# A change to a kernel

A Trainium2 kernel in Tile for eight cores. Each change is traced through the code before it is run; then its result is given, and at the end why.

## The inputs

From the reference program:

~~~python
D_MODEL = 1024
BATCH = 1
SEQ = 512
DEPTH = 2
GRID_W = 64
CTX_LEN = 256
N_MIXERS = 2
NORM_EPS = 1e-6
ATTN_HEADS = 16
ATTN_KV_HEADS = 4
HEAD_DIM = D_MODEL // ATTN_HEADS
ATTN_GROUP = ATTN_HEADS // ATTN_KV_HEADS
Q_WIDTH = ATTN_HEADS * HEAD_DIM
KV_WIDTH = ATTN_KV_HEADS * HEAD_DIM
QKV_WIDTH = Q_WIDTH + 2 * KV_WIDTH
AXIS_DIM = HEAD_DIM // 2
ROPE_THETA = 10000.0
Q_BLOCK = 128
HGRN_WIDTH = D_MODEL
HGRN_EXPAND = 128
HGRN_HEADS = HGRN_WIDTH // HGRN_EXPAND
HGRN_DK = HGRN_EXPAND
HGRN_DV = HGRN_WIDTH // HGRN_HEADS
HGRN_CHUNK = 64
FFN_HIDDEN = ((8 * D_MODEL // 3 + 255) // 256) * 256
N_ATTN_LAYERS = (DEPTH + 1) // 2
N_HGRN_LAYERS = DEPTH // 2
kernel_name = 'hybrid_gqa_hgrn2_adaln_prefix_dit'
_drawn_inputs = setup_float32
def setup_float32(seed: int = 0) -> dict:
    key = jax.random.key(0)
    ks = jax.random.split(key, 19)
    D = D_MODEL
    def nrm(k, shape, scale):
        return jax.random.normal(k, shape, jnp.float32) * scale
    return {
        'x': nrm(ks[0], (BATCH, SEQ, D), 1.0),
        'c': nrm(ks[1], (BATCH, D), 1.0),
        'ctx': nrm(ks[2], (BATCH, CTX_LEN, D), 1.0),
        'c_ctx': nrm(ks[3], (D,), 1.0),
        'ada_w': nrm(ks[4], (DEPTH, D, 6 * D), 0.5 * D ** -0.5),
        'ada_b': nrm(ks[5], (DEPTH, 6 * D), 0.02),
        'norm_mix_w': 1.0 + nrm(ks[6], (DEPTH, D), 0.05),
        'norm_ffn_w': 1.0 + nrm(ks[7], (DEPTH, D), 0.05),
        'attn_w_qkv': nrm(ks[8], (N_ATTN_LAYERS, D, QKV_WIDTH), D ** -0.5),
        'attn_q_norm': 1.0 + nrm(ks[9], (N_ATTN_LAYERS, HEAD_DIM), 0.05),
        'attn_k_norm': 1.0 + nrm(ks[10], (N_ATTN_LAYERS, HEAD_DIM), 0.05),
        'attn_w_o': nrm(ks[11], (N_ATTN_LAYERS, Q_WIDTH, D), Q_WIDTH ** -0.5),
        'hgrn_w_in': nrm(ks[12], (N_HGRN_LAYERS, D, 5 * HGRN_WIDTH), D ** -0.5),
        'hgrn_lb_logits': nrm(ks[13], (DEPTH, HGRN_WIDTH), 0.5),
        'hgrn_out_norm': 1.0 + nrm(ks[14], (N_HGRN_LAYERS, HGRN_WIDTH), 0.05),
        'hgrn_w_o': nrm(ks[15], (N_HGRN_LAYERS, HGRN_WIDTH, D), HGRN_WIDTH ** -0.5),
        'ffn_w_in': nrm(ks[16], (DEPTH, D, 2 * FFN_HIDDEN), D ** -0.5),
        'ffn_w_out': nrm(ks[17], (DEPTH, FFN_HIDDEN, D), FFN_HIDDEN ** -0.5),
        'final_norm_w': 1.0 + nrm(ks[18], (D,), 0.05),
    }
def setup_float32(seed=0):
    import zlib
    import numpy as np
    out = dict(_drawn_inputs(seed))
    spreads = {}
    factors = {'ctx': 3.822,
     'norm_mix_w': 3.68,
     'attn_q_norm': 8.0,
     'attn_k_norm': 8.0,
     'hgrn_out_norm': 7.002,
     'norm_ffn_w': 3.188}
    for name, (base, spread) in spreads.items():
        noise = np.random.default_rng([zlib.crc32(name.encode()), seed]).standard_normal(out[name].shape)
        drawn = base * np.exp(spread * noise) if base else spread * noise
        out[name] = __import__('jax').numpy.asarray(drawn.astype(out[name].dtype))
    for name, factor in factors.items():
        out[name] = (out[name] * factor).astype(out[name].dtype)
    return out
def setup_inputs():
    return {k: jnp.asarray(v).astype(jnp.bfloat16) for k, v in setup_float32(0).items()}
~~~

## The kernel

This version passes the check below. Parts that the changes do not touch are left out, as marked.

~~~python
import ml_dtypes
import numpy as np
import concourse.bass as bass
from concourse import mybir
BF = mybir.dt.bfloat16
F32 = mybir.dt.float32
FR = mybir.dt.float32r
U16 = mybir.dt.uint16
AF = mybir.ActivationFunctionType
OP = mybir.AluOpType
AX = mybir.AxisListType
G8 = [list(range(8))]
S8 = ("core_a", "core_b", "hbm")
EPS = 1e-6
# ... lines 15 to 25 left out
def _rope_tables():
    n, gw, ad = 512, 64, 32
# ... lines 28 to 35 left out
def kernel(tc, ins, outs):
    nc = tc.nc
    V, A, P, T, S = nc.vector, nc.scalar, nc.gpsimd, nc.tensor, nc.sync
# ... lines 39 to 50 left out
    with es:
        W = es.enter_context(tc.sbuf_pool(name="w", bufs=1))
        K = es.enter_context(tc.sbuf_pool(name="k", bufs=1))
        X = es.enter_context(tc.sbuf_pool(name="x", bufs=2))
        PS = es.enter_context(tc.psum_pool(name="ps", bufs=4))
        PB = es.enter_context(tc.psum_pool(name="pb", bufs=2))
        def wt(shape, dt=BF, name=None, tag=None):
            return W.tile(shape, dt, name=name, tag=tag or name)
        def psb(name="mm"):
            return PS.tile([128, 512], F32, tag="mm", name=name)
# ... lines 61 to 64 left out
        h2_all, h3_all, fin_all, r1, o1_all = h1_all, h1_all, h1_all, r0, o0_all
        every = mod_all + o0_all + h1_all + r0
        order = contextlib.ExitStack()
# ... lines 68 to 71 left out
        def gather(dst, src):
            sem = next(sem_iter)
            n = cc.remote_dma_broadcast_einops(dst[:], src, remote_sem=sem, repeat="R p f -> S p R f")
            cc.wait_inc(sem, n, acquire=[dst[:]])
        def alltoall(dst, src):
            sem = next(sem_iter)
            n = cc.remote_dma_broadcast_einops(dst[:], src, remote_sem=sem, rearrange="R p S f -> S p R f")
            cc.wait_inc(sem, n, acquire=[dst[:]])
# ... lines 80 to 85 left out
        A.dma_start(out=vrow1[0:8, :], in_=ins["c"][0, :].rearrange("(c p) -> c p", p=128))
        A.dma_start(out=vrow1[8:16, :], in_=ins["c_ctx"][:].rearrange("(c p) -> c p", p=128))
        identb = wt([128, 128], BF, "identb")
# ... lines 89 to 97 left out
        A.dma_start(out=vrow[32:44, :], in_=ins["ada_b"][:, :].rearrange("l (c p) -> (l c) p", p=128))
        P.dma_start(out=vrow[0:16, :], in_=ins["norm_mix_w"][:, :].rearrange("l (c p) -> (l c) p", p=128))
        P.dma_start(out=vrow[16:32, :], in_=ins["norm_ffn_w"][:, :].rearrange("l (c p) -> (l c) p", p=128))
        A.dma_start(out=vrow[44:52, :], in_=ins["hgrn_out_norm"][0, :].rearrange("(c p) -> c p", p=128))
        P.dma_start(out=vrow[52:60, :], in_=ins["final_norm_w"][:].rearrange("(c p) -> c p", p=128))
        P.dma_start(out=vrow[60:62, :], in_=ins["hgrn_lb_logits"][:, :])
# ... lines 104 to 106 left out
        def load_x(i):
            t = X.tile([128, D], BF, tag="t2k", bufs=7, name=f"x{i}")
            if i >= 2:
                V.tensor_copy(t[0:1, 0:1], mine0[0][0:1, 0, 0:1])
            src = ins["ctx"][0, i * 128:(i + 1) * 128, :] if i < 2 else ins["x"][0, (i - 2) * 128:(i - 1) * 128, :]
# ... lines 112 to 125 left out
        const = wt([128, 512], F32, "const")
# ... lines 127 to 130 left out
        P.dma_start(out=qkw[:, 0, :], in_=ins["attn_q_norm"][0:1, :].partition_broadcast(128))
        P.dma_start(out=qkw[:, 1, :], in_=ins["attn_k_norm"][0:1, :].partition_broadcast(128))
        identr = wt([128, 128], FR, "identr")
        wz = wt([128, 512], BF, "wz")
        V.memset(wz[:], 0.0)
        def warm(n):
            ps = psb("ps_warm")
            for _ in range(n):
                T.matmul(ps[:], identb[:], wz[:], start=True, stop=True)
        wo0 = wt([128, 8, 128], BF, "wo0")
        hwi = wt([128, 8, 5, 128], BF, "hwi")
        wo1 = wt([128, 8, 128], BF, "wo1")
        fwi = [wt([128, 8, 2, 352], BF, "fwi0")]
        fwo = [wt([128, 3, D], BF, f"fwo{l}") for l in range(2)]
        masks = wt([128, 2, 512], U16, "masks")
        def hold(tile_ap, src_ap):
            P.tensor_copy(tile_ap, src_ap)
        def load_ffn(l):
            for au in range(2):
                S.dma_start(
                    out=fwi[l][:, :, au, :],
                    in_=ins["ffn_w_in"][l, :, bass.ds(pid * 352 + au * 2816, 352)].rearrange("(c p) n -> p c n", p=128),
                )
            S.dma_start(out=fwo[l][:, 0:2, :], in_=ins["ffn_w_out"][l, 0:256, :].rearrange("(c p) n -> p c n", p=128))
            S.dma_start(out=fwo[l][0:96, 2, :], in_=ins["ffn_w_out"][l, 256:352, :])
# ... lines 156 to 168 left out
        onesb = wt([128, 128], BF, "onesb")
        P.memset(onesb[:], 1.0)
        mhalf = wt([128, 8], F32, "mhalf")
# ... lines 172 to 184 left out
        sc = wt([128, 8, 2, 2], BF, "silu_c")
# ... lines 186 to 199 left out
        def mod_stage(l):
# ... lines 201 to 206 left out
            psv = ps[:, 0:24].rearrange("p (j x l) -> p j x l", x=2, l=2)
# ... lines 208 to 277 left out
        ps = psb("ps_b4")
# ... lines 279 to 288 left out
        bbc = wt([128, 2, 256], F32, "bbc")
        A.copy(bbc[:].rearrange("p n c -> p (n c)"), psb_[:])
# ... lines 291 to 293 left out
        qT = wt([128, 768], FR, "qT")
        kT = wt([128, 768], FR, "kT")
        vv = wt([128, 6, 64], BF, "vv")
        def qkv_mm(p):
            ps = psb("ps_qkv")
            n = 1 if p == 0 else 0
            for i in range(2):
                for k in range(8):
                    t0 = (2 * p + i) * 128
                    T.matmul(ps[:, i * 256:(i + 1) * 256], xT[:, k, t0:t0 + 128], wr[n][:, k, :], start=k == 0, stop=k == 7)
            return ps
        def qkv_a(p, ps):
            n = 1 if p == 0 else 0
            r = X.tile([128, 2, 256], F32, tag="t2k", bufs=7, name="qkv")
            for i in range(2):
                V.scalar_tensor_tensor(r[:, i, :], ps[:, i * 256:(i + 1) * 256], rsx[:, 2 * p + i:2 * p + i + 1], bbc[:, n, :], OP.mult, OP.add)
            sq = X.tile([128, 2, 192], BF, tag="junk", bufs=1, name="qsq")
            ss = X.tile([128, 6], F32, tag="qss", name="qss")
            for i in range(2):
                for h in range(3):
                    A.activation(sq[:, i, 64 * h:64 * h + 64], r[:, i, 64 * h:64 * h + 64], AF.Square, accum_out=ss[:, 3 * i + h:3 * i + h + 1])
            t1 = X.tile([128, 2, 192], F32, tag="t2k", bufs=7, name="qt1")
            tl = slice(2 * p, 2 * p + 2)
            V.tensor_tensor(t1[:, :, 0:128].rearrange("p i (h d) -> p i h d", h=2), r[:, :, 0:128].rearrange("p i (h d) -> p i h d", h=2),
                            cw[:, tl, 0, :].unsqueeze(2).to_broadcast([128, 2, 2, 64]), OP.mult)
            V.tensor_tensor(t1[:, :, 128:192], r[:, :, 128:192], cw[:, tl, 1, :], OP.mult)
            if p:
                t2 = X.tile([128, 2, 192], F32, tag="t2k", bufs=7, name="qt2")
                for i in range(2):
                    for h, hn_, eng in ((0, 2, V if i else P), (2, 1, V)):
                        ov = t2[:, i, 64 * h:64 * (h + hn_)].rearrange("p (h a b c) -> p h a b c", h=hn_, a=2, b=2)
                        iv = r[:, i, 64 * h:64 * (h + hn_)].rearrange("p (h a b c) -> p h a b c", h=hn_, a=2, b=2)
                        for b in range(2):
                            sv = sw[:, 2 * p + i, 1 if h == 2 else 0, :].rearrange("p (a b c) -> p a b c", a=2, b=2)[:, :, b, :]
                            eng.tensor_tensor(ov[:, :, :, b, :], iv[:, :, :, 1 - b, :], sv.unsqueeze(1).to_broadcast([128, hn_, 2, 16]), OP.mult)
            rsq(ss[:], ss[:], 64)
            P.tensor_copy(vv[:, 2 * p:2 * p + 2, :], r[:, :, 192:256])
            if p:
                V.tensor_tensor(t1[:], t1[:], t2[:], OP.add)
            return t1, ss
        def qkv_b(p, t1, ss):
            qk = X.tile([128, 2, 4, 64], FR, tag="t2k", bufs=7, name="qk")
            V.tensor_tensor(qk[:, 0, 0:3, :], t1[:, 0, :].rearrange("p (h d) -> p h d", h=3),
                            ss[:, 0:3].unsqueeze(2).to_broadcast([128, 3, 64]), OP.mult)
            V.tensor_tensor(qk[:, 1, 0:3, :], t1[:, 1, :].rearrange("p (h d) -> p h d", h=3),
                            ss[:, 3:6].unsqueeze(2).to_broadcast([128, 3, 64]), OP.mult)
            for i in range(2):
                A.activation(qk[:, i, 3, :], t1[:, i, 128:192], AF.Copy, scale=ss[:, 3 * i + 2:3 * i + 3])
            pq = PS.tile([128, 2, 2, 128], FR, tag="mm", name="ps_qkT")
            for i in range(2):
                T.transpose(pq[:, 0, i, :], qk[:, i, 0:2, :].rearrange("p h d -> p (h d)"), identr[:])
                T.transpose(pq[:, 1, i, :], qk[:, i, 2:4, :].rearrange("p h d -> p (h d)"), identr[:])
            A.copy(qT[:, 256 * p:256 * p + 256], pq[:, 0].rearrange("p i n -> p (i n)").bitcast(F32))
            A.copy(kT[:, 256 * p:256 * p + 256], pq[:, 1].rearrange("p i n -> p (i n)").bitcast(F32))
        def attn_scores(i, h):
            ns = 2 if i < 2 else 6
            sl = slice(64 * h, 64 * h + 64)
            sc_ = PB.tile([128, 1024], F32, tag="sc", name="ps_sc")
            n = ns * 128
            for lo in range(0, n, 512):
                hi = min(n, lo + 512)
                T.matmul(sc_[:, lo:hi], qT[sl, i * 128:(i + 1) * 128], kT[sl, lo:hi], start=True, stop=True)
            st = X.tile([128, 4], F32, tag="ast", bufs=4, name="ast")
            V.tensor_reduce(st[:, 1:2], sc_[:, 0:n], AX.X, OP.max, negate=True)
            pr = X.tile([128, 768], BF, tag="t2k", bufs=7, name="prob")
            A.activation(pr[:, 0:n], sc_[:, 0:n], AF.Exp, bias=st[:, 1:2], accum_out=st[:, 2:3])
            return st, pr
        attn_o = {}
        def attn_tr(i, h, st, pr):
# ... lines 363 to 365 left out
            for j in range(ns):
                T.transpose(pT[:, j * 128:(j + 1) * 128], pr[:, j * 128:(j + 1) * 128], identb[:])
            pb = X.tile([128, 768], BF, tag="t2k", bufs=7, name="probT")
            (A.copy if h else V.tensor_copy)(pb[:, 0:n], pT[:, 0:n])
            V.reciprocal(st[:, 3:4], st[:, 2:3])
            return i, h, st, pb
        def attn_pv(i, h, st, pb):
            ns = 2 if i < 2 else 6
            if h == 0:
                attn_o[i] = X.tile([128, 128], BF, tag="o_tm", name="o_tm")
                if i % 2 == 0:
                    attn_o["pay", i // 2] = X.tile([128, 256], BF, tag="opay", name="opay")
            o, pay = attn_o[i], attn_o["pay", i // 2]
            po = psb("ps_o")
            for j in range(ns):
                T.matmul(po[:, 0:64], pb[:, j * 128:(j + 1) * 128], vv[:, j, :], start=j == 0, stop=j == ns - 1)
            V.tensor_scalar(o[:, 64 * h:64 * h + 64], po[:, 0:64], st[:, 3:4], None, OP.mult)
        def attn_oT(i, h):
            if h == 1:
                o, pay = attn_o[i], attn_o["pay", i // 2]
                pT2 = PS.tile([128, 128], BF, tag="mm", name="ps_oT")
                T.transpose(pT2[:], o[:], identb[:])
                A.copy(pay[:, (i % 2) * 128:(i % 2) * 128 + 128], pT2[:])
                if i % 2:
                    gather(o0_all[i // 2], pay[:])
        def payload_a(h, s):
            pay = X.tile([128, 260], BF, tag="pay", name="pay")
            sq = X.tile([128, 256], BF, tag="psq", name="psq")
            A.activation(sq[:], h, AF.Square)
            V.tensor_scalar(pay[:, 0:256], h, s, None, OP.mult)
            return pay, sq
        def payload_b(pay, sq, dst):
            ps = psb("ps_ss")
            for i in range(2):
                T.matmul(ps[:, i:i + 1], sq[:, i * 128:(i + 1) * 128], onesb[:, 0:1], start=True, stop=True)
            V.tensor_copy(pay[:, 256:258], ps[:, 0:2])
            V.tensor_tensor(pay[:, 258:260], ps[:, 0:2], pay[:, 256:258], OP.subtract)
            gather(dst, pay[:])
        def proj_residual(src, wo, h, gate, n):
            ps = psb("ps_y")
            for k in range(8):
                T.matmul(ps[:, 0:n], wo[:, k, :], src(k), start=k == 0, stop=k == 7)
            V.scalar_tensor_tensor(h, ps[:, 0:n], gate, h, OP.mult, OP.add)
        def rstd_tok(hall):
            ss = X.tile([128, 2], F32, tag="rss", name="rss")
            V.tensor_reduce(ss[:], hall[:, :, 256:260].rearrange("p r (x i) -> p i r x", i=2), AX.XY, OP.add)
            rt = X.tile([128, 2], FR, tag="rst", bufs=6, name="rst")
            rsq(rt[:], ss[:], D)
            return rt
        def rstd_bcast(rt):
            ps = psb("ps_rb")
            for i in range(2):
                T.matmul(ps[:, i * 128:(i + 1) * 128], rt[:, i:i + 1].to_broadcast([128, 128]), identr[:], start=True, stop=True)
            rb = X.tile([128, 256], F32, tag="rb", name="rb")
            A.copy(rb[:], ps[:, 0:256])
            return rb
        HT = ((0, 128), (1, 128), (2, 96))
        def ffn_bias(l):
            shb = wt([128, 8, 2], BF, f"shb2_{l}")
            V.tensor_copy(shb[:], mods[l]["sh2"])
            ps = psb("ps_fb")
            for ht, m in HT:
                for au in range(2):
                    o = (ht * 2 + au) * 2
                    for k in range(8):
                        T.matmul(ps[0:m, o:o + 2], fwi[l][:, k, au, ht * 128:ht * 128 + m], shb[:, k, :], start=k == 0, stop=k == 7)
            fb = wt([128, 3, 2, 2], F32, f"fb{l}")
            V.tensor_copy(fb[:, 0:2].rearrange("p t a n -> p (t a n)"), ps[:, 0:8])
            V.tensor_copy(fb[0:96, 2].rearrange("p a n -> p (a n)"), ps[0:96, 8:12])
            fbh = wt([128, 3, 2], F32, f"fbh{l}")
            V.tensor_scalar(fbh[:, 0:2], fb[:, 0:2, 0, :], 0.5, None, OP.mult)
            V.tensor_scalar(fbh[0:96, 2], fb[0:96, 2, 0, :], 0.5, None, OP.mult)
            return fb, fbh
        class Ffn:
            def __init__(self, l, hall, fbs, n, dst):
                self.l, self.hall, self.fbs, self.n, self.dst = l, hall, fbs, n, dst
                self.ps, self.au, self.tt, self.ab = {}, {}, {}, {}
                self.actt = self.sendt = None
            def rs(self):
                self.rt = rstd_tok(self.hall)
            def rb(self):
                self.rbt = rstd_bcast(self.rt)
            def mm(self, ht, aus=(0, 1)):
                m = HT[ht][1]
                if 0 in aus:
                    self.ps[ht] = psb("ps_ff")
                for au in aus:
                    for k in range(8):
                        T.matmul(self.ps[ht][0:m, au * 256:(au + 1) * 256], fwi[self.l][:, k, au, ht * 128:ht * 128 + m],
                                 self.hall[:, k, 0:256], start=k == 0, stop=k == 7)
            def post_a(self, ht):
# ... lines 457 to 459 left out
                au_ = X.tile([128, 2, 256], F32, tag="t2k", bufs=7, name="au")
                V.tensor_tensor(au_[0:m], self.ps[ht][0:m, :].rearrange("p (a t) -> p a t", a=2),
                                self.rbt[0:m, :].unsqueeze(1).to_broadcast([m, 2, 256]), OP.mult)
                ab = X.tile([128, 256], BF, tag="silu", bufs=4, name="ab")
                tt = X.tile([128, 256], BF, tag="silu", bufs=4, name="tt")
                A.activation(tt[0:m, :], au_[0:m, 0, :], AF.Tanh, scale=0.5, bias=fbh[0:m, ht, n:n + 1])
                A.activation(ab[0:m, :], au_[0:m, 0, :], AF.Identity, bias=fb[0:m, ht, 0, n:n + 1])
                self.au[ht], self.tt[ht], self.ab[ht] = au_, tt, ab
            def post_b(self, ht):
                m = HT[ht][1]
                tt, ab, au_ = self.tt[ht], self.ab[ht], self.au[ht]
                if self.actt is None:
                    self.actt = X.tile([128, 3, 256], BF, tag="act", name="act")
                V.scalar_tensor_tensor(tt[0:m, :], tt[0:m, :], 1.0, ab[0:m, :], OP.add, OP.mult)
                V.scalar_tensor_tensor(self.actt[0:m, ht, :], au_[0:m, 1, :], self.fbs[0][0:m, ht, 1, self.n:self.n + 1], tt[0:m, :], OP.add, OP.mult)
            def out(self, c):
                if self.sendt is None:
                    self.sendt = X.tile([128, 8, 256], BF, tag="send", name="send")
                ps = psb("ps_fo")
                for d in range(2):
                    for ht, m in HT:
                        T.matmul(ps[:, d * 256:(d + 1) * 256], fwo[self.l][0:m, ht, (2 * c + d) * 128:(2 * c + d + 1) * 128],
                                 self.actt[0:m, ht, :], start=ht == 0, stop=ht == 2)
                (A.copy if c % 2 else V.tensor_copy)(self.sendt[:, 2 * c:2 * c + 2, :].rearrange("p c n -> p (c n)"), ps[:])
                if c == 3:
                    alltoall(self.dst, self.sendt[:])
        def ffn_sum(r, h, gate):
            ps = psb("ps_rs")
            for k in range(8):
                T.matmul(ps[:, 0:256], identb[:], r[:, k, :], start=k == 0, stop=k == 7)
            V.scalar_tensor_tensor(h, ps[:, 0:256], gate, h, OP.mult, OP.add)
# ... lines 491 to 495 left out
        def gl(p):
            return 1 if p == 0 else 0
        stash = {}
        def wo_a0(p):
            proj_residual(lambda k: o0_all[p][:, k, :], wo0, hp(p), g1[0][:, gl(p):gl(p) + 1], 256)
            stash["w", p] = payload_a(hp(p), s2o[0][:, gl(p):gl(p) + 1])
        def wo_b0(p):
            payload_b(*stash["w", p], h1_all[p])
        def sum_a0(p):
            ffn_sum(r0[p], hp(p), g2[0][:, gl(p):gl(p) + 1])
            stash["s", p] = payload_a(hp(p), s1o[:, gl(p):gl(p) + 1])
        def sum_b0(p):
            payload_b(*stash["s", p], h2_all[p])
# ... lines 509 to 514 left out
        pss.append(qkv_mm(2))
        sum_x(4)
        qa.append(qkv_a(1, pss[1]))
# ... lines 518 to 520 left out
        fb0 = ffn_bias(0)
        qa.append(qkv_a(2, pss[2]))
# ... lines 523 to 526 left out
        hold(adaw[1][0:1, 0, 0:1], vv[0:1, 0, 0:1])
        load_group2()
        P.tensor_copy(hT[:], xT[:, bass.ds(ppid, 1), :].rearrange("p o t -> p (o t)").bitcast(F32))
        F = [Ffn(0, h1_all[p], fb0, gl(p), r0[p]) for p in range(3)]
# ... lines 531 to 533 left out
        def mod1():
            mod_use(1)
            g1.append(own_gate(1, 16, "g1_1"))
            g2.append(own_gate(1, 40, "g2_1", 0.5))
            s2o.append(own(mods[1]["s2"], "s2o_1"))
            return own(mods[1]["s1"], "s1o_1")
        for step in range(nu + 3):
# ... lines 541 to 558 left out
            if step == 12:
                F[0].mm(0, (1,))
                F[0].rb()
                s1o = mod1()
                m1 = mods[1]
            if step == 13:
                wo_a0(1)
                F[0].mm(1)
                F[0].post_a(0)
            if step == 14:
                wo_b0(1)
        fno = wt([128, 1], F32, "fno")
        V.tensor_copy(fno[:], fnorm[:, bass.ds(vpid, 1)])
        F[0].mm(2)
        F[0].post_a(1)
        F[0].post_b(0)
        F[0].post_a(2)
        F[0].post_b(1)
        F[0].post_b(2)
        F[1].rs()
        F[1].mm(0)
        F[0].out(0)
        F[0].out(1)
        wo_a0(2)
        F[0].out(2)
        F[0].out(3)
        wo_b0(2)
        ap2 = wt([128, 24, 512], BF, "arest_pads", tag="big2")
        arest = [ap2[:, 6 * d:6 * d + 6] for d in range(2)]
        pad12 = ap2[:, 12:24]
        adiag = [wt([128, 512], BF, f"adiag{d}", tag="qT" if d == 0 else "kT") for d in range(2)]
# ... lines 590 to 597 stand in the diff
        F[1].post_a(1)
        F[1].post_b(0)
        F[1].post_a(2)
        F[1].post_b(1)
        F[1].post_b(2)
        F[2].rs()
        F[2].mm(0)
        F[1].out(0)
        sum_a0(0)
        F[1].out(1)
        F[1].out(2)
        sum_b0(0)
        F[1].out(3)
        F[2].rb()
        F[2].mm(1)
        F[2].post_a(0)
        F[2].mm(2)
        F[2].post_a(1)
        F[2].post_b(0)
# ... lines 617 to 624 stand in the diff
        V.tensor_copy(shb1[:], m1["sh1"])
        hbr = wt([2, 640], FR, "hbr", tag="big0")
        ps = psb("ps_hb")
        for k in range(8):
            T.matmul(ps[0:2, :], shb1[:, k, :], hwi[:, k, 0:4, :].rearrange("p j n -> p (j n)"), start=k == 0, stop=k == 7)
        A.copy(hbr[:, 0:512], ps[0:2, :])
        ps = psb("ps_vb")
        for k in range(8):
            T.matmul(ps[0:2, 0:128], shb1[:, k, :], hwi[:, k, 4, :], start=k == 0, stop=k == 7)
        A.copy(hbr[:, 512:640], ps[0:2, 0:128])
        hb = wt([128, 4, 2], F32, "hb")
        hbh = wt([128, 4, 2], F32, "hbh")
        bv = wt([128, 2, 128], F32, "bv")
        F[2].out(0)
        sum_a0(1)
        F[2].out(1)
        F[2].out(2)
        sum_b0(1)
        F[2].out(3)
        ps = psb("ps_hbT")
        for j in range(4):
            T.matmul(ps[:, 2 * j:2 * j + 2], hbr[:, j * 128:(j + 1) * 128], identr[0:2, 0:2], start=True, stop=True)
        for n in range(2):
            T.matmul(ps[:, 128 + n * 128:256 + n * 128], identr[0:2, n:n + 1].to_broadcast([2, 128]), hbr[:, 512:640], start=True, stop=True)
        V.tensor_copy(hb[:].rearrange("p j n -> p (j n)"), ps[:, 0:8])
        V.tensor_scalar(hbh[:].rearrange("p j n -> p (j n)"), ps[:, 0:8], 0.5, None, OP.mult)
        V.tensor_copy(bv[:].rearrange("p n c -> p (n c)"), ps[:, 128:384])
        lb = wt([128, 5], F32, "lb")
        V.tensor_tensor(lb[:, 0:1], lbl[:, 0:1], lbl[:, 1:2], OP.subtract)
        V.tensor_scalar(lb[:, 0:1], lb[:, 0:1], 80.0, None, OP.min)
        A.activation(lb[:, 0:1], lb[:, 0:1], AF.Exp)
        V.tensor_scalar(lb[:, 0:1], lb[:, 0:1], 1.0, None, OP.add)
        V.reciprocal(lb[:, 1:2], lb[:, 0:1])
        V.tensor_scalar(lb[:, 2:3], lb[:, 1:2], -1.0, 1.0, OP.mult, OP.add)
        V.tensor_scalar(lb[:, 2:3], lb[:, 2:3], 0.5, None, OP.mult)
        V.tensor_scalar(lb[:, 3:4], lb[:, 1:2], LB_FLOOR, lb[:, 2:3], OP.max, OP.add)
        V.tensor_scalar(lb[:, 4:5], lb[:, 2:3], -1.0, None, OP.mult)
        oml, lbf, noml = lb[:, 2:3], lb[:, 3:4], lb[:, 4:5]
        sgw = wt([128, 4, 768], F32, "sgw", tag="big0")
        sg = [sgw[:, d] for d in range(2)]
        gw = [sgw[:, 2 + d] for d in range(2)]
        kk = [wt([128, 768], BF, f"kk{d}") for d in range(2)]
# ... lines 667 to 848 stand in the diff
            proj_residual(lambda k: o1_all[p][:, k, :], wo1, hp(p + 1), g1[1][:, 0:1], 256)
            pays.append(payload_a(hp(p + 1), s2o[1][:, 0:1]))
            if p:
                warm(2)
            payload_b(*pays[p], h3_all[p])
        dump("hmid1", hT[:])
        def sum_a1(p):
            ffn_sum(r1[p], hp(p + 1), g2[1][:, 0:1])
            stash["t", p] = payload_a(hp(p + 1), fno[:, 0:1])
        def sum_b1(p):
            payload_b(*stash["t", p], fin_all[p])
        warm(8)
        for g in G:
            g.rs()
            g.mm(0)
            if g is G[1]:
                for c in range(4):
                    G[0].out(c)
            g.rb()
            g.mm(1)
            g.post_a(0)
            g.mm(2)
            g.post_a(1)
            g.post_b(0)
            g.post_a(2)
            g.post_b(1)
            g.post_b(2)
        warm(2)
# ... lines 877 to 883 left out
        for p in range(2):
            if p:
                sum_a1(1)
                warm(2)
                sum_b1(1)
                warm(6)
            rt = rstd_tok(fin_all[p])
            for i in range(2):
                ps = PS.tile([128, 8, 128], BF, tag="mm", name="ps_fT")
                for c in range(8):
                    T.transpose(ps[:, c, :], fin_all[p][:, c, i * 128:(i + 1) * 128], identb[:])
                ot = X.tile([128, D], BF, tag="t2k", bufs=7, name="ot")
                if i:
                    A.activation(ot[:], ps[:].rearrange("p c n -> p (c n)"), AF.Copy, scale=rt[:, i:i + 1].bitcast(F32))
                else:
                    V.tensor_scalar(ot[:], ps[:].rearrange("p c n -> p (c n)"), rt[:, i:i + 1].bitcast(F32), None, OP.mult)
                t0 = 256 * p + 128 * i
                S.dma_start(out=out[0, t0:t0 + 128, :], in_=ot[:])
        order.close()
~~~

## The check

Each version is built for the chip and then run in the instruction-level simulator with its race detector on. The run must end, and the outputs must be finite and agree with the reference within bounds. A version can fail by a data race, a semaphore race, a deadlock, NaN or inf, wrong values, a read of memory that it has not written, or a refusal by the build. The simulator fills memory that was never written with NaN and refuses most reads of bytes that still belong to an earlier tile. Tile gives a tile its slot at its first write; tiles of one tag take their slots in the order in which the code first writes them, while other ready work may be reordered; a deadlock over slots is found when the kernel is built. The race detector takes semaphore waits and drains, with what follows from them, as order. Queue order serves between TensorE's matmuls and transposes, except in the row-tile case below; on another engine it does not order a compute instruction's write after an earlier compute instruction's read, whatever the distance. It also counts as data races, when nothing orders them, two engines on one PSUM bank and 32-partition quadrant, reads included; two matmuls from different row tiles of one tiling mode into one bank and quadrant; and two Pool instructions in which different Q7 cores both read or both write the same 16 partitions, the cores being counted from each operand's start partition. A wait on an engine's compute instruction covers its earlier compute instructions. Most reads of SBUF or PSUM bytes last written under another tensor's name are refused, padding included.

## Change 1, to the kernel above

~~~diff
--- before.py
+++ after.py
@@ -590,8 +590,8 @@
         F[1].rb()
         F[1].mm(1)
         F[1].post_a(0)
-        for i in range(6):
-            P.memset(pad12[:, i, :], 0.0)
+        for d in range(2):
+            P.memset(pad12[:, 6 * d + 1 - d, :], 0.0)
         for k in range(8):
             P.tensor_scalar(wo1[:, k, :], wo1[:, k, :], onorm[:, k:k + 1], None, OP.mult)
         F[1].mm(2)
@@ -617,8 +617,6 @@
         F[2].post_a(2)
         F[2].post_b(1)
         F[2].post_b(2)
-        for i in range(6, 12):
-            P.memset(pad12[:, i, :], 0.0)
         for d in range(2):
             P.memset(adiag[d][:], 0.0)
         shb1 = wt([128, 8, 2], BF, "shb1")
@@ -667,182 +665,308 @@
         qgv = wt([128, 1792], BF, "qgv", tag="qkvh")
         qh, gh = qgv[:, 0:512], qgv[:, 512:1024]
         vh = qgv[:, 1024:1792].rearrange("p (j n) -> p j n", j=6)
-        def hin(p):
-            n = gl(p)
-            hn = h2_all[p]
-            t0 = 256 * p
-            rt = rstd_tok(hn)
-            ps = psb("ps_z")
-            for d in range(2):
-                for k in range(8):
-                    T.matmul(ps[:, d * 256:(d + 1) * 256], hwi[:, k, 2 + d, :], hn[:, k, 0:256], start=k == 0, stop=k == 7)
-            psv = psb("ps_v")
-            for i in range(2):
-                for k in range(8):
-                    T.matmul(psv[:, i * 128:(i + 1) * 128], hn[:, k, i * 128:(i + 1) * 128], hwi[:, k, 4, :], start=k == 0, stop=k == 7)
-            rb = rstd_bcast(rt)
-            rb2 = rb[:].unsqueeze(1).to_broadcast([128, 2, 256])
-            tz = X.tile([128, 2, 256], F32, tag="t2k", bufs=7, name="tz")
-            V.tensor_tensor(tz[:], ps[:].rearrange("p (a t) -> p a t", a=2), rb2, OP.mult)
-            for d in range(2):
-                A.activation(sg[d][:, t0:t0 + 256], tz[:, d, :], AF.Tanh, scale=0.5, bias=hbh[:, 2 + d, n:n + 1])
-                V.tensor_scalar(kk[d][:, t0:t0 + 256], sg[d][:, t0:t0 + 256], noml, oml, OP.mult, OP.add)
-            for i in range(2):
-                V.scalar_tensor_tensor(vh[:, 2 * p + i, :], psv[:, i * 128:(i + 1) * 128], rt[:, i:i + 1].bitcast(F32), bv[:, n, :], OP.mult, OP.add)
-            if p > 0:
-                ps = psb("ps_qg")
-                for d in range(2):
-                    for k in range(8):
-                        T.matmul(ps[:, d * 256:(d + 1) * 256], hwi[:, k, d, :], hn[:, k, 0:256], start=k == 0, stop=k == 7)
-                tq = X.tile([128, 2, 256], F32, tag="t2k", bufs=7, name="tq")
-                V.tensor_tensor(tq[:], ps[:].rearrange("p (a t) -> p a t", a=2), rb2, OP.mult)
-                A.activation(qh[:, t0 - 256:t0], tq[:, 0, :], AF.Identity, bias=hb[:, 0, n:n + 1])
-                A.activation(gh[:, t0 - 256:t0], tq[:, 1, :], AF.Tanh, scale=0.5, bias=hbh[:, 1, n:n + 1])
-        hin(0)
-        sum_a0(2)
-        warm(4)
-        sum_b0(2)
-        hin(1)
-        hin(2)
-        fwi.append(wt([128, 8, 2, 352], BF, "fwi1"))
-        hold(fwi[1][0:1, 0, 0, 0:1], qh[0:1, 511:512])
-        load_ffn(1)
-        order.close()
-        A.activation(sgw[:, 2:4, :].rearrange("p d t -> p (d t)"), sgw[:, 0:2, :].rearrange("p d t -> p (d t)"), AF.Ln, scale=oml, bias=lbf)
         cls = wt([128, 1552], F32, "cls", tag="big3")
         cl = [cls[:, 0:772], cls[:, 772:1288]]
         cx = cls[:, 1288:1548]
         for t in (cl[0], cl[1], cx):
             P.memset(t[:, 0:1], 0.0)
-        def scan(dst, g, n):
-            V.tensor_tensor_scan(dst, onesb[:, 0:1].to_broadcast([128, n]), g, 0.0, OP.mult, OP.add)
-        scan(cl[0][:, 1:769], gw[0], 768)
-        scan(cl[1][:, 1:513], gw[1][:, 256:768], 512)
-        scan(cx[:, 1:257], gw[1][:, 0:256], 256)
+        def scan(c, g, lo, hi):
+            V.tensor_tensor_scan(c[:, 1 + lo:1 + hi], onesb[:, 0:1].to_broadcast([128, hi - lo]), g, c[:, lo:lo + 1] if lo else 0.0, OP.mult, OP.add)
+        def logs(d, lo, hi):
+            A.activation(gw[d][:, lo:hi], sg[d][:, lo:hi], AF.Ln, scale=oml, bias=lbf)
+        hs = {}
+        def hin_mm(p):
+            hn = h2_all[p]
+            hs["rt", p] = rstd_tok(hn)
+            hs["z", p] = ps = psb("ps_z")
+            for d in range(2):
+                for k in range(8):
+                    T.matmul(ps[:, d * 256:(d + 1) * 256], hwi[:, k, 2 + d, :], hn[:, k, 0:256], start=k == 0, stop=k == 7)
+            hs["v", p] = psv = psb("ps_v")
+            for i in range(2):
+                for k in range(8):
+                    T.matmul(psv[:, i * 128:(i + 1) * 128], hn[:, k, i * 128:(i + 1) * 128], hwi[:, k, 4, :], start=k == 0, stop=k == 7)
+            hs["rb", p] = rstd_bcast(hs["rt", p])
+        def hin_qg(p):
+            hn = h2_all[p]
+            hs["q", p] = ps = psb("ps_qg")
+            for d in range(2):
+                for k in range(8):
+                    T.matmul(ps[:, d * 256:(d + 1) * 256], hwi[:, k, d, :], hn[:, k, 0:256], start=k == 0, stop=k == 7)
+        def hin_z(p):
+            n = gl(p)
+            t0 = 256 * p
+            tz = X.tile([128, 2, 256], F32, tag="t2k", bufs=7, name="tz")
+            V.tensor_tensor(tz[:], hs["z", p][:].rearrange("p (a t) -> p a t", a=2), hs["rb", p][:].unsqueeze(1).to_broadcast([128, 2, 256]), OP.mult)
+            for d in range(2):
+                A.activation(sg[d][:, t0:t0 + 256], tz[:, d, :], AF.Tanh, scale=0.5, bias=hbh[:, 2 + d, n:n + 1])
+        def hin_k(p):
+            t0 = 256 * p
+            for d in range(2):
+                V.tensor_scalar(kk[d][:, t0:t0 + 256], sg[d][:, t0:t0 + 256], noml, oml, OP.mult, OP.add)
+        def hin_v(p):
+            n = gl(p)
+            for i in range(2):
+                V.scalar_tensor_tensor(vh[:, 2 * p + i, :], hs["v", p][:, i * 128:(i + 1) * 128], hs["rt", p][:, i:i + 1].bitcast(F32), bv[:, n, :], OP.mult, OP.add)
+        def hin_tq(p):
+            tq = hs["tq", p] = X.tile([128, 2, 256], F32, tag="t2k", bufs=7, name="tq")
+            V.tensor_tensor(tq[:], hs["q", p][:].rearrange("p (a t) -> p a t", a=2), hs["rb", p][:].unsqueeze(1).to_broadcast([128, 2, 256]), OP.mult)
+        def hin_q(p):
+            A.activation(qh[:, 256 * p - 256:256 * p], hs["tq", p][:, 0, :], AF.Identity, bias=hb[:, 0, 0:1])
+        def hin_g(p):
+            A.activation(gh[:, 256 * p - 256:256 * p], hs["tq", p][:, 1, :], AF.Tanh, scale=0.5, bias=hbh[:, 1, 0:1])
+        hin_mm(0)
+        hin_z(0)
+        hin_k(0)
+        hin_v(0)
+        sum_a0(2)
+        warm(4)
+        sum_b0(2)
+        hin_mm(1)
+        hin_z(1)
+        hin_qg(1)
+        hin_k(1)
+        hin_v(1)
+        for d in range(2):
+            logs(d, 0, 512)
+        hin_tq(1)
+        hin_q(1)
+        hin_g(1)
+        scan(cl[0], gw[0][:, 0:512], 0, 512)
+        scan(cl[1], gw[1][:, 256:512], 0, 256)
+        hin_mm(2)
+        scan(cx, gw[1][:, 0:256], 0, 256)
+        hin_z(2)
+        hin_qg(2)
+        hin_v(2)
+        hin_k(2)
+        for d in range(2):
+            logs(d, 512, 768)
+        hin_tq(2)
+        hin_q(2)
+        fwi.append(wt([128, 8, 2, 352], BF, "fwi1"))
+        hold(fwi[1][0:1, 0, 0, 0:1], qh[0:1, 511:512])
+        load_ffn(1)
         lat = [cl[0][:, 257:769], cl[1][:, 0:512]]
         def refs(d, start, step, n):
             base = (256 if d == 0 else 0) + start
             return cl[d][:, base:base + (n - 1) * step + 1:step]
-        npad = 0
-        pads = {}
+        LV = (16, 32, 64, 128, 256)
+        h5 = lambda name: X.tile([128, 512], BF, tag="h1k", bufs=10, name=name)
+        lv = [{}, {}]
         for d in range(2):
-            for B in (64, 32, 16):
-                for r in ("q", "k"):
-                    pads[d, B, r] = pad12[:, npad]
-                    npad += 1
-        tot = wt([128, 1], F32, "tot")
-        nref = wt([128, 2], F32, "nref")
-        V.tensor_scalar(nref[:, 0:1], cl[0][:, 256:257], -1.0, None, OP.mult)
+            for i, B in enumerate(LV[:3]):
+                lv[d][B] = (pad12[:, 6 * d + 2 * i], pad12[:, 6 * d + 2 * i + 1])
         po = PB.tile([128, 1024], F32, tag="sc", name="ps_oh")
+        pin = PB.tile([128, 1024], F32, tag="sc", name="ps_in")
         first = [True]
         def av(lhsT, rhs, lo, hi):
             T.matmul(po[:, lo:hi], lhsT, rhs, start=first[0], stop=False, skip_group_check=True)
             first[0] = False
         vl = lambda j: vh[:, 2 + j, :]
+        chunk = lambda j: slice(j * 128, (j + 1) * 128)
         for d in range(2):
-            k_lat = kk[d][:, 256:768]
-            e = X.tile([128, 512], BF, tag="h1k", bufs=10, name="e_cq")
-            qc = X.tile([128, 512], BF, tag="h1k", bufs=10, name="qc")
-            kc = X.tile([128, 256], BF, tag="h1k", bufs=10, name="kc")
+            T.matmul(pin[:, 512 * d:512 * d + 512], identb[:], wz[:], start=True, stop=False, skip_group_check=True)
+        warm(12)
+        st_ = [{}, {}]
+        dmw = wt([128, 2, 6, 32], F32, "dmw", tag="const")
+        epw = wt([128, 2, 2, 6, 32], BF, "epw", tag="bbc")
+        def mids(d):
+            return refs(d, 8, 16, 32)
+        def s_dd(d, eng):
+            dd = st_[d]["dd"] = X.tile([128, 512], F32, tag="t2k", bufs=7, name="dd")
+            eng.tensor_tensor(dd[:].rearrange("p (b n) -> p b n", b=32), lat[d].rearrange("p (b n) -> p b n", b=32),
+                              mids(d).unsqueeze(2).to_broadcast([128, 32, 16]), OP.subtract)
+        def s_dm(d, eng):
+            for i, B in enumerate(LV):
+                nb = 256 // B
+                eng.tensor_tensor(dmw[:, d, i, :].rearrange("p (b m) -> p b m", b=nb), mids(d).rearrange("p (b m) -> p b m", b=nb),
+                                  refs(d, B, 2 * B, nb).unsqueeze(2).to_broadcast([128, nb, B // 8]), OP.subtract)
+            end = cl[0][:, 256:257] if d == 0 else cl[1][:, 512:513]
+            eng.tensor_tensor(dmw[:, d, 5, :], mids(d), end.to_broadcast([128, 32]), OP.subtract)
+        def s_e(d):
+            ep, en = h5("ep"), h5("en")
+            A.activation(ep[:], st_[d]["dd"][:], AF.Exp)
+            A.activation(en[:], st_[d]["dd"][:], AF.Exp, scale=-1.0)
+            st_[d]["e"] = (ep, en)
+        def s_em(d):
+            for x, sc_ in enumerate((-1.0, 1.0)):
+                A.activation(epw[:, d, x], dmw[:, d], AF.Exp, scale=sc_)
+        def s_qk(d):
+            ep, en = st_[d]["e"]
+            qf, kf = h5("qf"), h5("kf")
+            V.tensor_tensor(qf[:], qh, (en if d else ep)[:], OP.mult)
+            V.tensor_tensor(kf[:], kk[d][:, 256:768], (ep if d else en)[:], OP.mult)
+            st_[d]["f"] = (qf, kf)
+        def s_lv(d, B, eng=V):
+            qf, kf = st_[d]["f"]
+            nb, m, i = 256 // B, B // 16, LV.index(B)
+            if B not in lv[d]:
+                lv[d][B] = (h5("lvl")[:], h5("lvr")[:])
+            w = lambda a: a.rearrange("p (b h m n) -> p b h m n", b=nb, h=2, m=m)
+            for x, src in ((0, qf if d else kf), (1, kf if d else qf)):
+                f = epw[:, d, x, i, :].rearrange("p (b h m) -> p b h m", b=nb, h=2)[:, :, x]
+                eng.tensor_tensor(w(lv[d][B][x])[:, :, x], w(src[:])[:, :, x], f.unsqueeze(3).to_broadcast([128, nb, m, 16]), OP.mult)
+        def s_kc(d):
             e2 = X.tile([128, 256], BF, tag="h1k", bufs=10, name="e_ck")
+            kc = st_[d]["kc"] = X.tile([128, 256], BF, tag="h1k", bufs=10, name="kc")
             if d == 0:
-                A.activation(e[:], lat[0], AF.Exp, bias=nref[:, 0:1])
                 A.activation(e2[:], cl[0][:, 1:257], AF.Exp, scale=-1.0, bias=cl[0][:, 256:257])
             else:
-                A.activation(e[:], lat[1], AF.Exp, scale=-1.0, bias=cl[1][:, 512:513])
                 A.activation(e2[:], cx[:, 0:256], AF.Exp)
-            V.tensor_tensor(qc[:], qh, e[:], OP.mult)
-            V.tensor_tensor(kc[:], kk[d][:, 0:256], e2[:], OP.mult)
-            for j in range(2):
-                ps = psb("ps_ac")
-                T.matmul(ps[:], kc[:, j * 128:(j + 1) * 128], qc[:], start=True, stop=True)
-                (A.copy if j else V.tensor_copy)(arest[d][:, j, :], ps[:])
-                av(vh[:, j, :], arest[d][:, j, :], 0, 512)
-            big = {}
-            for B in (256, 128, 64, 32, 16):
-                nb = 256 // B
-                dd = X.tile([128, 512], F32, tag="t2k", bufs=7, name="dd")
-                (P if B in (64, 16) else V).tensor_tensor(
-                    dd[:].rearrange("p (b n) -> p b n", b=nb),
-                    lat[d].rearrange("p (b n) -> p b n", b=nb),
-                    refs(d, B, 2 * B, nb).unsqueeze(2).to_broadcast([128, nb, 2 * B]), OP.subtract)
-                ee = X.tile([128, 512], BF, tag="h1k", bufs=10, name="ee")
-                ddv = dd[:].rearrange("p (b h n) -> p b h n", b=nb, h=2)
-                eev = ee[:].rearrange("p (b h n) -> p b h n", b=nb, h=2)
-                A.activation(eev[:, :, 0, :], ddv[:, :, 0, :], AF.Exp, scale=-1.0)
-                A.activation(eev[:, :, 1, :], ddv[:, :, 1, :], AF.Exp)
-                if B >= 128:
-                    qt = X.tile([128, 512], BF, tag="h1k", bufs=10, name="qt")
-                    kt = X.tile([128, 512], BF, tag="h1k", bufs=10, name="kt")
-                    qt, kt = qt[:], kt[:]
-                    big[B] = (qt, kt)
-                else:
-                    qt, kt = pads[d, B, "q"], pads[d, B, "k"]
-                qi, ki = (1, 0) if d == 0 else (0, 1)
-                w = lambda a: a.rearrange("p (b h n) -> p b h n", b=nb, h=2)
-                V.tensor_tensor(w(qt)[:, :, qi, :], w(qh)[:, :, qi, :], eev[:, :, qi, :], OP.mult)
-                V.tensor_tensor(w(kt)[:, :, ki, :], w(k_lat)[:, :, ki, :], eev[:, :, ki, :], OP.mult)
-            dd = X.tile([128, 512], F32, tag="t2k", bufs=7, name="dd")
-            V.tensor_tensor(dd[:].rearrange("p (b n) -> p b n", b=32), lat[d].rearrange("p (b n) -> p b n", b=32),
-                            refs(d, 8, 16, 32).unsqueeze(2).to_broadcast([128, 32, 16]), OP.subtract)
-            ep = X.tile([128, 512], BF, tag="h1k", bufs=10, name="ep")
-            en = X.tile([128, 512], BF, tag="h1k", bufs=10, name="en")
-            A.activation(ep[:], dd[:], AF.Exp)
-            A.activation(en[:], dd[:], AF.Exp, scale=-1.0)
-            qf = X.tile([128, 512], BF, tag="h1k", bufs=10, name="qf")
-            kf = X.tile([128, 512], BF, tag="h1k", bufs=10, name="kf")
-            V.tensor_tensor(qf[:], qh, (ep if d == 0 else en)[:], OP.mult)
-            V.tensor_tensor(kf[:], k_lat, (en if d == 0 else ep)[:], OP.mult)
-            psd = psb("ps_diag")
+            P.tensor_tensor(kc[:], kk[d][:, 0:256], e2[:], OP.mult)
+        def s_qc(d):
+            qc = st_[d]["qc"] = h5("qc")
+            V.tensor_tensor(qc[:].rearrange("p (b n) -> p b n", b=32), st_[d]["f"][0][:].rearrange("p (b n) -> p b n", b=32),
+                            epw[:, d, 1 - d, 5, :].unsqueeze(2).to_broadcast([128, 32, 16]), OP.mult)
+        def m_diag(d):
+            qf, kf = st_[d]["f"]
+            ps = st_[d]["psd"] = psb("ps_diag")
             for j in range(4):
-                c = slice(j * 128, (j + 1) * 128)
-                T.matmul(psd[:, c], kf[:, c], qf[:, c], start=True, stop=True)
-            V.copy_predicated(adiag[d][:], masks[:, d, :], psd[:])
+                T.matmul(ps[:, chunk(j)], kf[:, chunk(j)], qf[:, chunk(j)], start=True, stop=True)
+        def c_diag(d):
+            V.copy_predicated(adiag[d][:], masks[:, d, :], st_[d]["psd"][:])
+        def a_diag(d):
             for j in range(4):
-                av(vl(j), adiag[d][:, j * 128:(j + 1) * 128], j * 128, (j + 1) * 128)
+                av(vl(j), adiag[d][:, chunk(j)], j * 128, (j + 1) * 128)
+        def qk_of(d, B):
+            l, r = lv[d][B]
+            return (l, r) if d else (r, l)
+        def m_in(d, B):
+            q, k = qk_of(d, B)
+            o = 512 * d
+            for b in range(256 // B):
+                lo = 2 * B * b
+                ql, kl = (lo, lo + B) if d else (lo + B, lo)
+                kn = B
+                if B == 16:
+                    kl, kn = lo, 32
+                r = kl % 128
+                T.matmul(pin[r:r + kn, o + ql:o + ql + B], k[:, kl:kl + kn], q[:, ql:ql + B], start=False, stop=False, skip_group_check=True)
+        def m_128(d):
+            q, k = qk_of(d, 128)
+            ps = st_[d]["p128"] = psb("ps_128")
+            for x in range(2):
+                T.matmul(ps[:, chunk(x)], k[:, chunk(2 * x + d)], q[:, chunk(2 * x + 1 - d)], start=True, stop=True, skip_group_check=True)
+        def m_256(d):
+            q, k = qk_of(d, 256)
+            ps = st_[d]["p256"] = psb("ps_256")
+            for x in range(2):
+                T.matmul(ps[:, 256 * x:256 * x + 256], k[:, chunk(2 * d + x)], q[:, 256 * (1 - d):256 * (2 - d)], start=True, stop=True, skip_group_check=True)
+        def m_ctx(d, j):
+            ps = st_[d]["pc", j] = psb("ps_ac")
+            T.matmul(ps[:], st_[d]["kc"][:, chunk(j)], st_[d]["qc"][:], start=True, stop=True)
+        def cp(eng, dst, src):
+            (A.copy if eng is A else V.tensor_copy)(dst, src)
+        def c_in(d, eng):
+            cp(eng, arest[d][:, 2, :], pin[:, 512 * d:512 * d + 512])
+        def c_128(d, eng):
+            cp(eng, arest[d][:, 4, 0:256], st_[d]["p128"][:, 0:256])
+        def c_256(d, eng):
+            cp(eng, arest[d][:, 3, :], st_[d]["p256"][:])
+        def c_ctx(d, j, eng):
+            cp(eng, arest[d][:, j, :], st_[d]["pc", j][:])
+        def a_in(d):
             for j in range(4):
-                ps = psb("ps_ar")
-                c = slice(j * 128, (j + 1) * 128)
-                T.matmul(ps[:, c], pads[d, 64, "k"][:, c], pads[d, 64, "q"][:, c], start=True, stop=False, skip_group_check=True)
-                for B in (32, 16):
-                    for b in range(128 // (2 * B)):
-                        lo = 2 * B * b
-                        cc_ = slice(j * 128 + lo, j * 128 + lo + 2 * B)
-                        T.matmul(ps[lo:lo + 2 * B, cc_], pads[d, B, "k"][:, cc_], pads[d, B, "q"][:, cc_],
-                                 start=False, stop=False, skip_group_check=True)
-                lo, hi = j * 128, (j + 1) * 128
-                if (j % 2 == 0) == (d == 0):
-                    o_ = j + 1 if d == 0 else j - 1
-                    T.matmul(ps[:, o_ * 128:(o_ + 1) * 128], big[128][1][:, c], big[128][0][:, o_ * 128:(o_ + 1) * 128],
-                             start=True, stop=True, skip_group_check=True)
-                    lo, hi = min(lo, o_ * 128), max(hi, (o_ + 1) * 128)
-                if (j < 2) == (d == 0):
-                    t0 = 256 if d == 0 else 0
-                    T.matmul(ps[:, t0:t0 + 256], big[256][1][:, c], big[256][0][:, t0:t0 + 256],
-                             start=True, stop=True, skip_group_check=True)
-                    lo, hi = min(lo, t0), max(hi, t0 + 256)
-                (A.copy if j % 2 else V.tensor_copy)(arest[d][:, 2 + j, lo:hi], ps[:, lo:hi])
-                av(vl(j), arest[d][:, 2 + j, lo:hi], lo, hi)
-        oq = X.tile([128, 512], BF, tag="h1k", bufs=10, name="oq")
-        A.activation(oq[:], po[:, 0:512], AF.Square)
-        ps = psb("ps_oss")
-        for j in range(4):
-            T.matmul(ps[:, j:j + 1], oq[:, j * 128:(j + 1) * 128], onesb[:, 0:1], start=True, stop=True)
-        oss = wt([128, 4], F32, "oss")
-        ort = wt([128, 4], FR, "ort")
-        V.tensor_scalar(oss[:], ps[:, 0:4], 4.0 / 128.0, 4.0 * EPS, OP.mult, OP.add)
-        P.tensor_tensor(ort[:], oss[:], mhalf[:, 0:4], OP.pow)
-        ps = psb("ps_orb")
-        for j in range(4):
-            T.matmul(ps[:, j * 128:(j + 1) * 128], ort[:, j:j + 1].to_broadcast([128, 128]), identr[:], start=True, stop=True)
-        orr = X.tile([128, 512], F32, tag="t2k", bufs=7, name="orr")
-        V.scalar_tensor_tensor(orr[:], gh, 1.0, ps[:], OP.add, OP.mult)
-        opay = X.tile([128, 512], BF, tag="h1k", bufs=10, name="opay1")
-        V.tensor_tensor(opay[:], po[:, 0:512], orr[:], OP.mult)
+                av(vl(j), arest[d][:, 2, chunk(j)], j * 128, (j + 1) * 128)
+        def a_128(d):
+            for x in range(2):
+                t0 = (2 * x + 1 - d) * 128
+                av(vl(2 * x + d), arest[d][:, 4, chunk(x)], t0, t0 + 128)
+        def a_256(d):
+            for x in range(2):
+                av(vl(2 * d + x), arest[d][:, 3, 256 * x:256 * x + 256], 256 * (1 - d), 256 * (2 - d))
+        def a_ctx(d, j):
+            av(vh[:, j, :], arest[d][:, j, :], 0, 512)
+        scan(cl[0], gw[0][:, 512:768], 512, 768)
+        s_dd(0, V)
+        s_dm(0, P)
+        s_e(0)
+        s_em(0)
+        s_kc(0)
+        scan(cl[1], gw[1][:, 512:768], 256, 512)
+        s_dd(1, V)
+        s_dm(1, P)
+        s_qk(0)
+        m_diag(0)
+        s_e(1)
+        s_em(1)
+        s_kc(1)
+        hin_g(2)
+        s_qc(0)
+        m_ctx(0, 0)
+        m_ctx(0, 1)
+        c_ctx(0, 0, A)
+        c_ctx(0, 1, A)
+        s_lv(0, 256)
+        m_256(0)
+        a_ctx(0, 0)
+        a_ctx(0, 1)
+        c_256(0, A)
+        c_diag(0)
+        s_lv(0, 16)
+        m_in(0, 16)
+        s_lv(0, 32)
+        m_in(0, 32)
+        a_256(0)
+        s_lv(0, 64)
+        m_in(0, 64)
+        c_in(0, A)
+        s_lv(0, 128)
+        m_128(0)
+        a_diag(0)
+        c_128(0, A)
+        s_qk(1)
+        m_diag(1)
+        a_in(0)
+        s_qc(1)
+        m_ctx(1, 0)
+        m_ctx(1, 1)
+        c_ctx(1, 0, A)
+        c_ctx(1, 1, A)
+        a_128(0)
+        s_lv(1, 256)
+        m_256(1)
+        c_diag(1)
+        c_256(1, A)
+        a_ctx(1, 0)
+        a_ctx(1, 1)
+        s_lv(1, 16)
+        m_in(1, 16)
+        s_lv(1, 32)
+        m_in(1, 32)
+        a_256(1)
+        s_lv(1, 64)
+        m_in(1, 64)
+        c_in(1, A)
+        s_lv(1, 128)
+        m_128(1)
+        a_diag(1)
+        c_128(1, V)
+        fb1 = ffn_bias(1)
+        a_in(1)
+        a_128(1)
         for p in range(2):
-            gather(o1_all[p], opay[:, 256 * p:256 * p + 256])
-        order.enter_context(tc.manual_schedule())
-        fb1 = ffn_bias(1)
+            c = slice(256 * p, 256 * p + 256)
+            oq = X.tile([128, 256], BF, tag="h1k", bufs=10, name="oq")
+            A.activation(oq[:], po[:, c], AF.Square)
+            ps = psb("ps_oss")
+            for i in range(2):
+                T.matmul(ps[:, i:i + 1], oq[:, i * 128:(i + 1) * 128], onesb[:, 0:1], start=True, stop=True)
+            oss = X.tile([128, 2], F32, tag="rss", name="oss")
+            ort = hs["ort", p] = X.tile([128, 2], FR, tag="rst", bufs=6, name="ort")
+            V.tensor_scalar(oss[:], ps[:, 0:2], 4.0 / 128.0, 4.0 * EPS, OP.mult, OP.add)
+            P.tensor_tensor(ort[:], oss[:], mhalf[:, 0:2], OP.pow)
+        for p in range(2):
+            c = slice(256 * p, 256 * p + 256)
+            ps = psb("ps_orb")
+            for i in range(2):
+                T.matmul(ps[:, i * 128:(i + 1) * 128], hs["ort", p][:, i:i + 1].to_broadcast([128, 128]), identr[:], start=True, stop=True)
+            orr = X.tile([128, 256], F32, tag="t2k", bufs=7, name="orr")
+            V.scalar_tensor_tensor(orr[:], gh[:, c], 1.0, ps[:, 0:256], OP.add, OP.mult)
+            opay = X.tile([128, 256], BF, tag="h1k", bufs=10, name="opay1")
+            V.tensor_tensor(opay[:], po[:, c], orr[:], OP.mult)
+            gather(o1_all[p], opay[:])
         G = [Ffn(1, h3_all[p], fb1, 0, r1[p]) for p in range(2)]
         pays = []
         for p in range(2):
~~~

### Trace

1. Hunks in order.
   - Hunk 1: six Pool memsets of `pad12[:, 0..5]` become two, of `pad12[:, 6 * d + 1 - d, :]`.
   - Hunk 2: the memsets of `pad12[:, 6..11]` go; the `adiag` memsets stay.
   - Hunk 3, first part: `hin` is split into `hin_mm`, `hin_z`, `hin_k`, `hin_v`, `hin_qg`, `hin_tq`, `hin_q`, `hin_g`. The scans are chunked, `order.close()` in the middle goes, and the Ln runs per chunk.
   - Hunk 3, second part: the decay levels are rebuilt from `qf`, `kf` and factors `epw` (tag "bbc") from `dmw` (tag "const"). PSUM gains `pin` (tag "sc"), and the "mm" and "h1k" tags are reused. Output payloads go per `p`.

2. Scans. `scan(cl[0], gw[0][:, 0:512], 0, 512)` writes columns 1 to 512. The later `scan(cl[0], ..., 512, 768)` starts from `c[:, 512:513]`, which the first wrote, and fills 513 to 768. For `cl[1]`, 1 to 256 come first, then 257 to 512 with the seed at column 256. `cx` fills 1 to 256. Column 0 of each is zeroed by the loop `P.memset(t[:, 0:1], 0.0)`. `lat[0]` is 257:769 and `lat[1]` is 0:512, all written before `s_dd`. The Ln ranges 0:512 and 512:768 follow `hin_z(1)` and `hin_z(2)`. Nothing is unwritten here.

3. PSUM slots, tag "mm", four buffers. `hin_mm(1)` takes z, v and rb, and `hin_qg(1)` takes a fourth. z and rb's PSUM are drained by `hin_z` and `A.copy(rb...)`, v by `hin_v`, q by `hin_tq`. `hin_mm(2)` then starts with all of them drained. At `m_ctx(0, 0)`, `m_ctx(0, 1)` and `m_256(0)` the live banks are psd, two "ps_ac" and p256, making four; `c_ctx` is already issued and frees two. `m_128(0)` finds psd drained by `c_diag(0)`. Tag "sc" has two slots of two banks, held by `po` and `pin`. No cycle over banks appears.

4. Slots of "h1k", ten. First writes run ep0, en0, e_ck0, kc0, qf0, kf0, ep1, en1, e_ck1, kc1, and the eleventh is qc0. Its need is met, because ep0 and en0 have their last reader in `s_qk(0)`, issued before. For `lvl`, `lvr` at 128 in direction 0, e_ck0, kc0, qc0 and the 256 pair already have all their readers issued, so free slots exist while qf0 and kf0 stay live. That closes it, slots being taken from a free pool.

5. `pin` accumulation. The first write per bank is `T.matmul(pin[:, 512 * d:512 * d + 512], identb[:], wz[:], start=True, ...)`, which clears and zero-fills all 512 columns of all four quadrants and sets the bits. Later matmuls with `start=False` add; the Trainium skill's PSUM page states the add where the bit is set. `c_in` therefore reads no unwritten PSUM column. Each `m_in` output starts at r = kl % 128: for B=32, direction 0, r runs 0, 64, 0, 64 and so on with 32 rows; for B=64, r = 0 with 64 rows; direction 1 adds B. Starts are multiples of 32 and stay inside 128. For B=16, kl = lo and kn = 32, so r is 0, 32, 64 or 96. These are legal positions.

6. Which pad holds what. `lv[d][B] = (pad12[:, 6 * d + 2 * i], pad12[:, 6 * d + 2 * i + 1])` gives, for B=16 (i=0): direction 0, l = plane 0, r = plane 1; direction 1, l = plane 6, r = plane 7. `s_lv` writes `w(lv[d][B][x])[:, :, x]`: l gets only half 0 of each 2B block, r only half 1. For B=16 and b=0, l holds columns 0 to 15 and r holds 16 to 31; for b=8, l holds 256 to 271 and r 272 to 287; for b=15, l holds 480 to 495 and r 496 to 511.

7. What is read. `qk_of` returns `(l, r) if d else (r, l)`, so direction 0 has q = plane 1, k = plane 0; direction 1 has q = plane 6, k = plane 7. For B of 32 and 64, `k[:, kl:kl + kn]` with kn = B and `q[:, ql:ql + B]` name only the written halves: B=32, b=0, d=0 reads k 0:32 and q 32:64. For 128 and 256, the slices are also the written halves: `m_128(0)` reads k chunks 0 and 2, q chunks 1 and 3. No zero fill is needed there, which explains the removal of most memsets.

8. B=16 is the exception: `kl, kn = lo, 32`. Direction 0, b=0: k = plane 0, columns 0:32. Columns 0 to 15 were written by `s_lv(0, 16)`; columns 16 to 31 need another writer. Middle trip b=8: columns 272 to 287 likewise; last trip b=15: columns 496 to 511. Does the memset supply them?

9. The memset index is `6 * d + 1 - d`: d=0 gives 1, d=1 gives 6. Plane 1 is q of direction 0 and plane 6 is q of direction 1, by step 7. The k planes are 0 and 7. Hunks 1 and 2 deleted the other memsets, and no other printed line writes through `pad12`; `arest` covers only planes 0 to 11 of `ap2`, apart from `ap2[:, 12:24]`. So columns 16 to 31 of each 32 in plane 0 (and 0 to 15 in plane 7) have no writer in this tile. The zeros landed on q planes, whose other half nobody reads.

10. Effect. `ap2` sits at tag "big2", in a slot which an earlier tile may have used; its bytes are either that tile's or NaN. The first read is the stationary operand of `m_in(0, 16)`, b=0, and it is at fault on every schedule, since no instruction writes those bytes through this tile. For this matmul's operand the check refuses a read of an earlier tile's bytes, and treats unwritten memory as such a read; even a NaN in k would spread into rows 16 to 31 of `pin`.

11. Remaining places. `dmw` and `epw` are filled for all six factor rows by `s_dm` and `s_em` before `s_lv` and `s_qc`. `a_128` reads `arest[d][:, 4, 0:256]`, exactly what `c_128` writes. Pool's `tensor_tensor` operands in `s_dm` and `s_kc` are all SBUF. The tail writes `po` columns before squaring: `a_ctx` covers 0:512. No earlier fault stands out.

12. Weighing. The unfilled half of the B=16 k planes is certain on every schedule and comes before any comparison of values; nothing met earlier in the build or simulation was found. The forecast is a refused read of memory this tile never wrote, at the first `m_in(0, 16)` matmul.

Verdict before the run: it reads memory that it has not written, or goes out of bounds (chance of passing: 3 in 100).

### Result

The version produced NaN or inf.

~~~text
concourse.bass_interp.WorkerFailure: Worker process crashed during simulation: 1 (exit code 1), 2 (exit code 1), 3 (exit code 1), 4 (exit code 1), 5 (exit code 1), 6 (exit code 1), 7 (exit code 1), 8 (exit code 1)
Worker 1 raised bass_rust.NonfiniteError: dt.float32@dmw_1804_set:[[384, 128], [1, 192]]_acted has 1981 nonfinite elements, 8.060709635416668%
(The other workers' errors are in this exception's `raised`, and on stderr.)
~~~

## Trying a fix

Worker 1 reports 1981 nonfinite values in the Exp of `dmw[:, d]`: 6 rows of 32 over 128 partitions, 24576 values, 8.06%. `s_em` exponentiates all of them with both signs. The cumulative logs fall, so before a reference `mids` minus it is positive and only scale -1.0 is bounded; after it, only 1.0. The opposite sign, which no `s_lv` or `s_qc` reads, exceeds about 88.7 and overflows. The removed code chose one sign per half. Every value read is exp(-|difference|), so `min(-dmw, dmw)` before Exp, scale 1.0 in both planes, supplies it without limiting decay as a symmetric clamp would. The finding of steps 8 and 9 holds too: B=16 reads the unwritten halves of k planes 0 and 7; the memset must address plane `7 * d`.

~~~diff
--- before.py
+++ after.py
@@ -592,5 +592,5 @@
         F[1].post_a(0)
         for d in range(2):
-            P.memset(pad12[:, 6 * d + 1 - d, :], 0.0)
+            P.memset(pad12[:, 7 * d, :], 0.0)
         for k in range(8):
             P.tensor_scalar(wo1[:, k, :], wo1[:, k, :], onorm[:, k:k + 1], None, OP.mult)
@@ -791,6 +791,7 @@
             st_[d]["e"] = (ep, en)
         def s_em(d):
-            for x, sc_ in enumerate((-1.0, 1.0)):
-                A.activation(epw[:, d, x], dmw[:, d], AF.Exp, scale=sc_)
+            V.scalar_tensor_tensor(dmw[:, d], dmw[:, d], -1.0, dmw[:, d], OP.mult, OP.min)
+            for x in range(2):
+                A.activation(epw[:, d, x], dmw[:, d], AF.Exp)
         def s_qk(d):
             ep, en = st_[d]["e"]
~~~

Every exponent in `dmw` becomes at most zero, so both planes of `epw` lie between 0 and 1, and the values read keep their meaning up to rounding. The 2 memsets now fill the k planes 0 and 7 before `s_lv` overwrites one half. The new Vector instruction adds no tile and waits only for Pool's `s_dm`, so no slot cycle arises. The remaining risk is a further fault in the rebuilt second layer, in order or accuracy, which the overflow stopped short of. Chance of passing: 82 in 100.

The patched version passed the check.

The passing run confirms the two hunks together, not each alone; the patched version was not run on a chip. The patch cures the overflow at its source, and the memset hunk supplies the zeros that B=16 reads. Vector's `min` now waits for Pool's `s_dm(0, P)` ahead of `scan(cl[1], ...)`. Both planes of `epw` are now equal, so one Exp per direction and one plane would do.

## Why change 1 failed

The rule that decides the case is the message's: an activation whose result holds nonfinite elements stops the run, whether or not a later line reads them. No printed line reads the overflowed elements, so in the printed code only the checker objects to them.

Before the change each factor had its own exponent: `eev[:, :, 0, :]` was written with `scale=-1.0` and `eev[:, :, 1, :]` with the default scale. The context factors took their sign from the direction. Of these, no exponential was formed on a growing side. Only `ep` and `en`, which the change keeps, take both signs over the whole of `dd`, and there the exponent spans at most 8 steps from the middle of a block of 16.

The trace in hindsight. The forecast was wrong: the outcome was named from the `pad12` memsets, while the message reports `dmw`.

Step 11 is false: "No earlier fault stands out". It asked only whether `dmw` and `epw` were filled, not how large exp gets, and `s_em(0)` stands before `m_in(0, 16)`. Step 12 falls with it: "nothing met earlier in the build or simulation was found". Step 9 is false in "no other printed line writes through `pad12`": `s_lv` writes its halves, through `lv`.

What steps 6 to 9 say of which planes are q and k holds on recount. The second fault is real in the code, but no run showed it alone: the failing run stopped before it, and the patched version zeroes planes 0 and 7 together with the other repair.

To carry over. When a change computes exponentials of both signs over a whole factor table and reads only half of each, check the size of the exponent in the unread half too, since the simulator stopped here on an activation's nonfinite result, although no line reads the elements that overflow.
